# A change to a kernel

A Trainium2 kernel in Tile. Each change is traced through the code before it is run; then its result is given, and at the end why.

## The inputs

From the reference program:

~~~python
D_MODEL = 2048
BATCH = 1
SEQ = 1024
DEPTH = 1
DEC_BATCH = 8
DEC_SEQ = 8
PAST_LEN = 8192
PAGE_SIZE = 128
MIX = D_MODEL
W_A = MIX // 2
H_A = 16
HD_A = W_A // H_A
CONV_A = 4
C_LRU = 8.0
W_B = MIX // 4
CONV_B = 31
W_C = MIX // 4
H_C = 8
HD_C = W_C // H_C
CHUNK = 128
EPS = 1e-6
SPLITS = (W_A, W_A, W_B, W_B, W_B, W_C, W_C, W_C)
IN_COLS = sum(SPLITS)
kernel_name = "hybrid_lru_conformer_gmlp_decoder_step"
_first_inputs = setup_inputs
_narrow_inputs = setup_inputs
~~~

The reference program's inputs, by name, type and shape:

~~~text
x_prompt: float32 [1, 1024, 2048]
x_sample: float32 [8, 8, 2048]
c_prompt: float32 [1, 2048]
c_sample: float32 [8, 2048]
state_lru_conv: float32 [1, 8, 3, 1024]
state_lru_h: float32 [1, 8, 1024]
state_ccm_conv: float32 [1, 8, 30, 512]
norm_g: float32 [1, 2048]
w_ada: float32 [1, 2048, 6144]
b_ada: float32 [1, 6144]
w_in: float32 [1, 2048, 5120]
conv_a_w: float32 [1, 4, 1024]
conv_a_b: float32 [1, 1024]
lru_wa: float32 [1, 16, 64, 64]
lru_ba: float32 [1, 1024]
lru_wi: float32 [1, 16, 64, 64]
lru_bi: float32 [1, 1024]
lru_lam: float32 [1, 1024]
conv_b_w: float32 [1, 31, 512]
conv_b_b: float32 [1, 512]
ln_b_g: float32 [1, 512]
ln_b_b: float32 [1, 512]
ln_c_g: float32 [1, 512]
ln_c_b: float32 [1, 512]
gmlp_ws: float32 [1, 8, 128, 128]
gmlp_bs: float32 [1, 8, 128]
w_out: float32 [1, 2048, 2048]
final_g: float32 [2048]
~~~

## The kernel

This version passes the check below.

~~~python
from contextlib import ExitStack
import concourse.bass as bass
import concourse.tile as tile
from concourse import mybir
from concourse.masks import make_identity
from concourse._compat import with_exitstack
F32 = mybir.dt.float32
F32R = mybir.dt.float32r
AF = mybir.ActivationFunctionType
ALU = mybir.AluOpType
PSUM = bass.MemoryType.PSUM
P = 128
KT = 16
EPS = 1e-6
T0 = 512
NS = 64
T1 = T0 + NS
TM = T1
VEC = {}
_off = 0
for _n, _w in (("norm_g", 16), ("b_ada", 48), ("caw", 32), ("cab", 8), ("lba", 8), ("lbi", 8),
               ("lam", 8), ("cbw", 124), ("cbb", 4), ("lbg", 4), ("lbb", 4), ("lcg", 4),
               ("lcb", 4), ("fg", 16), ("h0", 64), ("sxa", 192), ("sglu", 960)):
    VEC[_n] = (_off, _w)
    _off += _w
NV = _off
XA, GA, GLA, GLB, GB, UU, VV, GC = 0, 8, 16, 20, 24, 28, 32, 36
IN_GROUP = [VV, VV + 1, VV + 2, VV + 3, GLB, GLA]
IN_SINGLE = ([GLB + 1, GLA + 1, GC, GC + 1, UU, UU + 1, UU + 2, UU + 3, GC + 2, GC + 3]
             + [GLB + 2, GLA + 2, XA, XA + 1, GA, GLB + 3, GLA + 3, XA + 2, GA + 1, XA + 3, GA + 2,
                XA + 4, GA + 3, XA + 5, GA + 4, GB, XA + 6, GA + 5, GB + 1, XA + 7, GA + 6, GB + 2,
                GB + 3, GA + 7])
OUT_K = [12, 13, 14, 15, 0, 1, 2, 3, 4, 8, 5, 9, 6, 10, 11, 7]
N_GRP = 6
N_OUT1 = 10
@with_exitstack
def decoder_layer(ctx: ExitStack, tc: tile.TileContext, a):
    nc = tc.nc
    cpool = ctx.enter_context(tc.tile_pool(name="cpool", bufs=1))
    xp = ctx.enter_context(tc.tile_pool(name="xp", bufs=17))
    mp = ctx.enter_context(tc.tile_pool(name="mp", bufs=16))
    sp_ = ctx.enter_context(tc.tile_pool(name="sp", bufs=4))
    wp = ctx.enter_context(tc.tile_pool(name="wp", bufs=2))
    stp = ctx.enter_context(tc.tile_pool(name="stp", bufs=2))
    pmm = ctx.enter_context(tc.tile_pool(name="pmm", bufs=3, space=PSUM))
    pmi = ctx.enter_context(tc.tile_pool(name="pmi", bufs=2, space=PSUM))
    HP = 4000
    def mi(name):
        return pmi.tile([P, 512], F32, tag="mi", name=name)
    vec = cpool.tile([P, NV], F32, name="vec")
    cT = cpool.tile([P, KT, 9], F32, name="cT")
    nc.sync.dma_start(cT, a["cT"])
    def vs(n, i=None, w=1):
        o, k = VEC[n]
        if i is None:
            return vec[:, o:o + k]
        return vec[:, o + i * w:o + (i + 1) * w]
    ident = cpool.tile([P, P], F32, name="ident")
    make_identity(nc, ident)
    sel = cpool.tile([P, 9], F32, name="sel")
    nc.vector.tensor_tensor(sel[0:18, :], ident[0:18, 0:9], ident[0:18, 9:18], op=ALU.add)
    one_d = cpool.tile([P, P], F32, name="one_d")
    nc.gpsimd.memset(one_d, 1.0 / 2048.0)
    one_c = cpool.tile([P, P], F32, name="one_c")
    nc.gpsimd.memset(one_c, 1.0 / 512.0)
    adam = cpool.tile([P, 48, 9], F32, name="adam")
    bs = cpool.tile([P, 4, P], F32, name="bs")
    sp8 = cpool.tile([P, 8], F32, name="sp8")
    nsp8 = cpool.tile([P, 8], F32, name="nsp8")
    car_xa = cpool.tile([P, 8, 3], F32, name="car_xa")
    car_h = cpool.tile([P, 8], F32, name="car_h")
    car_glu = cpool.tile([P, 4, 30], F32, name="car_glu")
    hs_out = cpool.tile([P, 8, 8], F32, name="hs_out")
    cs = cpool.tile([P, KT * 18 + 110], F32R, name="cs")
    nc.gpsimd.memset(car_xa, 0.0)
    nc.gpsimd.memset(car_h, 0.0)
    nc.gpsimd.memset(car_glu, 0.0)
    def split(raw, hi, lo):
        nc.scalar.copy(hi, raw)
        nc.vector.tensor_tensor(lo, raw, hi.bitcast(F32), op=ALU.subtract)
    def load_w(src, n):
        with tc.high_priority(HP):
            raw = wp.tile([P, 1024], F32, tag="wr", name="w_raw", bufs=3)
            nc.sync.dma_start(raw[:, :n], src)
            hi = wp.tile([P, 1024], F32R, tag="wh", name="w_hi")
            lo = wp.tile([P, 1024], F32R, tag="wl", name="w_lo")
            split(raw[:, :n], hi[:, :n], lo[:, :n])
        return hi, lo
    def small_w(src, rows, mask):
        raw = wp.tile([P, 256], F32, tag="sr", name="s_raw")
        n = src.shape[-1]
        nc.sync.dma_start(raw[0:rows, :n], src)
        if mask:
            v3 = raw[0:rows, :n].rearrange("p (a b) -> p a b", a=2)
            nc.gpsimd.affine_select(v3, v3, pattern=[[0, 2], [1, n // 2]], compare_op=ALU.is_ge,
                                    fill=0.0, base=0, channel_multiplier=-1)
        hi = wp.tile([P, 256], F32R, tag="sh", name="s_hi")
        lo = wp.tile([P, 256], F32R, tag="sl", name="s_lo")
        split(raw[0:rows, :n], hi[0:rows, :n], lo[0:rows, :n])
        return hi, lo
    def mm3(out, wh, wl, xh, xl, start, stop):
        nc.tensor.matmul(out, wh, xh, start=start, stop=False)
        nc.tensor.matmul(out, wh, xl, start=False, stop=False)
        nc.tensor.matmul(out, wl, xh, start=False, stop=stop)
    sg = cpool.tile([P, KT, 9], F32, name="sg")
    nc.scalar.activation(sg, cT, AF.Sigmoid)
    nc.vector.tensor_tensor(sg, sg, cT, op=ALU.mult)
    nc.gpsimd.memset(cs[:, KT * 18:].bitcast(F32), 0.0)
    cs3 = cs[:, :KT * 18].rearrange("p (k n) -> p k n", n=18)
    nc.scalar.copy(cs3[:, :, 0:9], sg)
    nc.vector.tensor_tensor(cs3[:, :, 9:18], sg, cs3[:, :, 0:9].bitcast(F32), op=ALU.subtract)
    def ada_chunk(n):
        ps = pmm.tile([P, 2, 512], F32, tag="mm", name="ps_ada")[:, 0, :]
        for b in range(8):
            hi, lo = load_w(a["w_ada"][n, b], 1024)
            for j in range(2):
                k = 2 * b + j
                st = cs[:, k * 18:k * 18 + P]
                nc.tensor.matmul(ps, st, hi[:, j * 512:(j + 1) * 512], start=(k == 0), stop=False)
                nc.tensor.matmul(ps, st, lo[:, j * 512:(j + 1) * 512], start=False, stop=(k == 15))
        ada_fin(n, ps)
    def ada_fin(n, ps):
        with tc.high_priority(HP):
            rows = sp_.tile([P, 512], F32, tag="xr", name="rows")
            nc.scalar.copy(rows[0:18, :], ps[0:18, :])
            pt = mi("ps_adat")
            for j in range(4):
                nc.tensor.matmul(pt[:, j * 9:(j + 1) * 9], rows[0:18, j * P:(j + 1) * P],
                                 sel[0:18, :], start=True, stop=True)
            dst = adam[:, n * 4:n * 4 + 4, :]
            o = VEC["b_ada"][0] + n * 4
            nc.vector.tensor_tensor(dst, pt[:, 0:36].rearrange("p (a b) -> p a b", b=9),
                                    vec[:, o:o + 4].unsqueeze(2).to_broadcast([P, 4, 9]), op=ALU.add)
            if 4 <= n < 8:
                o = VEC["norm_g"][0] + (n - 4) * 4
                nc.vector.scalar_tensor_tensor(
                    dst, dst, 1.0, vec[:, o:o + 4].unsqueeze(2).to_broadcast([P, 4, 9]),
                    op0=ALU.add, op1=ALU.mult)
    def halves(T):
        return [(0, 512)] if T == T0 else [(0, 288), (288, 576)]
    def rstd_of(src, T, ones, pool, tag):
        nch = T // P + (1 if T % P else 0)
        R = pool.tile([P, TM], F32, tag=tag, name="rstd", bufs=1 if tag == "R0" else None)
        pv = mi("ps_var")
        w = min(T, T0) // P
        for c in range(nch):
            n = min(P, T - c * P)
            nc.tensor.matmul(pv[0:n, c:c + 1], src[:, c * P:c * P + n], ones[:, 0:1], start=True, stop=True)
        st = stp.tile([P, 4, 8], F32, tag="st", name="st")
        v, r, q = st[:, 0, 0:nch], st[:, 1, 0:nch], st[:, 2, 0:nch]
        groups = [(P, 0, w)] + ([(T - T0, w, nch)] if nch > w else [])
        for (p, u, e) in groups:
            v, r, q = st[0:p, 0, u:e], st[0:p, 1, u:e], st[0:p, 2, u:e]
            nc.vector.tensor_scalar(v, pv[0:p, u:e], EPS, None, op0=ALU.add)
            nc.scalar.activation(q, v, AF.Sqrt)
            nc.vector.reciprocal(r, q)
            nc.vector.tensor_tensor(q, r, r, op=ALU.mult)
            nc.vector.tensor_tensor(q, q, v, op=ALU.mult)
            nc.vector.tensor_scalar(q, q, -0.5, 1.5, op0=ALU.mult, op1=ALU.add)
            nc.vector.tensor_tensor(r, r, q, op=ALU.mult)
        for (u, e) in ((0, T0), (T0, T)):
            if u == e:
                continue
            pb = mi("ps_bc")
            for c in range(u // P, (e + P - 1) // P):
                n = min(P, e - c * P)
                o = c * P - u
                nc.tensor.matmul(pb[:, o:o + n], st[0:n, 1, c:c + 1].to_broadcast([n, P]), ident[0:n, 0:n],
                                 start=True, stop=True)
            nc.scalar.copy(R[:, u:e], pb[:, 0:e - u])
        return R
    def norm_x(k, x, R, T):
        sh, sc = adam[:, k, :], adam[:, 16 + k, :]
        hi = xp.tile([P, TM], F32R, tag="xh", name="xn_hi")
        lo = xp.tile([P, TM], F32R, tag="xl", name="xn_lo")
        nc.vector.scalar_tensor_tensor(x[:, :T0], x[:, :T0], sc[:, 0:1], R[:, :T0], op0=ALU.mult, op1=ALU.mult)
        nc.scalar.activation(hi[:, :T0], x[:, :T0], AF.Identity, bias=sh[:, 0:1])
        nc.vector.scalar_tensor_tensor(lo[:, :T0], x[:, :T0], sh[:, 0:1], hi[:, :T0].bitcast(F32),
                                       op0=ALU.add, op1=ALU.subtract)
        if T > T0:
            s3 = x[:, T0:T1].rearrange("p (b l) -> p b l", l=8)
            nc.vector.tensor_tensor(x[:, T0:T1], x[:, T0:T1], R[:, T0:T1], op=ALU.mult)
            nc.vector.tensor_tensor(s3, s3, sc[:, 1:9].unsqueeze(2).to_broadcast([P, 8, 8]), op=ALU.mult)
            nc.vector.tensor_tensor(s3, s3, sh[:, 1:9].unsqueeze(2).to_broadcast([P, 8, 8]), op=ALU.add)
            nc.scalar.copy(hi[:, T0:T1], x[:, T0:T1])
            nc.vector.tensor_tensor(lo[:, T0:T1], x[:, T0:T1], hi[:, T0:T1].bitcast(F32), op=ALU.subtract)
        return hi, lo
    def pview(ps, j, T):
        return ps[:, j, :] if T == T0 else ps[:, :, :288]
    def sview(t, T):
        return t[:, :T0] if T == T0 else t[:, :T1].rearrange("p (a b) -> p a b", a=2)
    def mm_unit(ps, j, wh, wl, xh, xl, T, start, stop):
        if T == T0:
            mm3(ps[:, j, :], wh, wl, xh[:, :T0], xl[:, :T0], start, stop)
        else:
            for (h, (u, v)) in enumerate(halves(T)):
                mm3(ps[:, h, :v - u], wh, wl, xh[:, u:v], xl[:, u:v], start, stop)
    R_next = {}
    def stats_x1(tp):
        acc = tp.tile([P, TM], F32, tag="t", name="acc_x")
        for k in range(KT):
            x = sp_.tile([P, TM], F32, tag="xr", name="x_s")
            nc.sync.dma_start(x[:, :T1], a["x1"][k])
            if k == 0:
                nc.scalar.activation(acc[:, :T1], x[:, :T1], AF.Square)
            else:
                nc.scalar.activation(x[:, :T1], x[:, :T1], AF.Square)
                nc.vector.tensor_tensor(acc[:, :T1], acc[:, :T1], x[:, :T1], op=ALU.add)
        R_next["R"] = rstd_of(acc, T1, one_d, tp, "t")
    class Part:
        pass
    def run_mix(tp, part, T):
        samp = T > T0
        mx = {}
        pads = {}
        sigs = {}
        def mxt(k):
            if k not in mx:
                mx[k] = mp.tile([P, TM], F32, tag="mx", name=f"mx{k}")
            return mx[k]
        def tt(name, dt=F32):
            return tp.tile([P, TM], dt, tag="t", name=name)
        def layernorm(vsrc):
            s = tt("ln_s")
            nc.vector.tensor_tensor(s[:, :T], vsrc[0][:, :T], vsrc[1][:, :T], op=ALU.add)
            nc.vector.tensor_tensor(s[:, :T], s[:, :T], vsrc[2][:, :T], op=ALU.add)
            nc.vector.tensor_tensor(s[:, :T], s[:, :T], vsrc[3][:, :T], op=ALU.add)
            for (u, v) in halves(T):
                ps = mi("ps_mean")
                nc.tensor.matmul(ps[:, :v - u], one_c, s[:, u:v], start=True, stop=True)
                for i in range(4):
                    nc.vector.tensor_tensor(vsrc[i][:, u:v], vsrc[i][:, u:v], ps[:, :v - u], op=ALU.subtract)
            s2 = tt("ln_s2")
            nc.scalar.activation(s2[:, :T], vsrc[0][:, :T], AF.Square)
            for i in range(1, 4):
                q = tt("ln_q")
                nc.scalar.activation(q[:, :T], vsrc[i][:, :T], AF.Square)
                nc.vector.tensor_tensor(s2[:, :T], s2[:, :T], q[:, :T], op=ALU.add)
            rs = rstd_of(s2, T, one_c, tp, "t")
            for i in range(4):
                nc.vector.tensor_tensor(vsrc[i][:, :T], vsrc[i][:, :T], rs[:, :T], op=ALU.mult)
        def group_c():
            vt = [mxt(12 + i) for i in range(4)]
            layernorm(vt)
            for i in range(4):
                v = vt[i]
                nc.scalar.activation(v[:, :T], v[:, :T], AF.Identity, scale=vs("lcg", i), bias=vs("lcb", i))
                if samp:
                    nc.sync.dma_start(a["o_vn"][i], v[:, T0:T1])
                wh, wl = small_w(a["ws"][i], P, True)
                th = tt("tok_h", F32R)
                tl = tt("tok_l", F32R)
                pt = mi("ps_tr")
                for c in range(4):
                    nc.tensor.transpose(pt[:, c * P:(c + 1) * P], v[:, c * P:(c + 1) * P], ident)
                nc.scalar.copy(th[:, :T0], pt)
                nc.vector.tensor_tensor(tl[:, :T0], pt, th[:, :T0].bitcast(F32), op=ALU.subtract)
                if samp:
                    uh, ul = small_w(a["wss"][i], NS, True)
                    sh = tp.tile([P, P], F32R, tag="tsh", name="ts_h", bufs=1)
                    sl = tp.tile([P, P], F32R, tag="tsl", name="ts_l", bufs=1)
                    p2 = mi("ps_trs")
                    nc.tensor.transpose(p2[0:NS, 0:P], v[:, T0:T1], ident)
                    nc.scalar.copy(sh[0:NS, :], p2[0:NS, 0:P])
                    nc.vector.tensor_tensor(sl[0:NS, :], p2[0:NS, 0:P], sh[0:NS, :].bitcast(F32), op=ALU.subtract)
                for cc in range(2):
                    pm = mi("ps_mix")
                    for c in range(2):
                        q = 2 * cc + c
                        mm3(pm[:, c * 256:(c + 1) * 256], th[:, q * P:(q + 1) * P], tl[:, q * P:(q + 1) * P],
                            wh, wl, True, True)
                    for h in range(2):
                        r = slice(h * 64, (h + 1) * 64)
                        src = pm.rearrange("p (c x t) -> p c x t", c=2, x=2)[r, :, h, :]
                        dst = v[r, cc * 256:(cc + 1) * 256].rearrange("p (c t) -> p c t", c=2)
                        nc.vector.tensor_tensor(dst, src, bs[r, i:i + 1, :].to_broadcast([64, 2, P]), op=ALU.add)
                if samp:
                    p3 = mi("ps_mixs")
                    mm3(p3[:, 0:P], sh[0:NS, :], sl[0:NS, :], uh[0:NS, 0:P], ul[0:NS, 0:P], True, True)
                    for h in range(2):
                        r = slice(h * 64, (h + 1) * 64)
                        src = p3[r, h * 64:(h + 1) * 64].rearrange("p (b t) -> p b t", t=8)
                        dst = v[r, T0:T1].rearrange("p (b t) -> p b t", t=8)
                        nc.vector.tensor_tensor(dst, src, bs[r, i:i + 1, 0:8].to_broadcast([64, 8, 8]), op=ALU.add)
        def put_pad(pad, H, write):
            write(pad[:, H:H + T0] if not samp else None)
        def conv(pad, H, out, wname, bname, i):
            W = H + 1
            w = vs(wname, i, W)
            b = vs(bname, i)
            nc.vector.tensor_scalar(out[:, :T0], pad[:, 0:T0], w[:, 0:1], b, op0=ALU.mult, op1=ALU.add)
            for j in range(1, W):
                nc.vector.scalar_tensor_tensor(out[:, :T0], pad[:, j:j + T0], w[:, j:j + 1], out[:, :T0],
                                               op0=ALU.mult, op1=ALU.add)
            if samp:
                ps3 = pad[:, H + T0:].rearrange("p (b l) -> p b l", b=8)
                o3 = out[:, T0:T1].rearrange("p (b l) -> p b l", b=8)
                nc.vector.tensor_scalar(o3, ps3[:, :, 0:8], w[:, 0:1], b, op0=ALU.mult, op1=ALU.add)
                for j in range(1, W):
                    nc.vector.scalar_tensor_tensor(o3, ps3[:, :, j:j + 8], w[:, j:j + 1], o3,
                                                   op0=ALU.mult, op1=ALU.add)
        def pieces(ps, j, pad, H):
            if not samp:
                return [(ps[:, j, :], pad[:, H:H + T0], 0, T0)]
            p3 = pad[:, H + T0:].rearrange("p (b l) -> p b l", b=8)
            return [(ps[:, 0, 0:288], pad[:, H:H + 288], 0, 288),
                    (ps[:, 1, 0:224], pad[:, H + 288:H + T0], 288, T0),
                    (ps[:, 1, 224:288].rearrange("p (b l) -> p b l", b=8), p3[:, :, H:], T0, T1)]
        def hist(pad, H, car, state):
            nc.gpsimd.tensor_copy(pad[:, 0:H], car)
            if samp:
                p3 = pad[:, H + T0:].rearrange("p (b l) -> p b l", b=8)
                nc.gpsimd.tensor_copy(p3[:, :, 0:H], state.rearrange("p (b l) -> p b l", b=8))
        def new_hist(pad, H, car, state):
            nc.gpsimd.tensor_copy(car, pad[:, T0:T0 + H])
            if samp:
                p3 = pad[:, H + T0:].rearrange("p (b l) -> p b l", b=8)
                nc.gpsimd.tensor_copy(state.rearrange("p (b l) -> p b l", b=8), p3[:, :, 8:8 + H])
        def glu(i, ps, j):
            H = 30
            pad = tp.tile([P, H + T0 + 8 * (H + 8)], F32, tag="pb", name="pad_b", bufs=2)
            state = vs("sglu", i, 240)
            hist(pad, H, car_glu[:, i, :], state)
            with tc.high_priority(HP // 2):
                s = sigs.pop(i)
                for (src, dst, u, v) in pieces(ps, j, pad, H):
                    sv = s[:, u:v] if len(src.shape) == 2 else s[:, u:v].rearrange("p (b l) -> p b l", b=8)
                    nc.vector.tensor_tensor(dst, src, sv, op=ALU.mult)
            new_hist(pad, H, car_glu[:, i, :], state)
            with tc.high_priority(-300):
                conv(pad, H, mxt(8 + i), "cbw", "cbb", i)
            def ln_b():
                bt = [mxt(8 + q) for q in range(4)]
                layernorm(bt)
                for q in range(4):
                    z = bt[q]
                    s = tt("lb_s")
                    nc.scalar.activation(s[:, :T], z[:, :T], AF.Sigmoid, scale=vs("lbg", q), bias=vs("lbb", q))
                    nc.vector.tensor_scalar(z[:, :T], z[:, :T], vs("lbg", q), vs("lbb", q), op0=ALU.mult, op1=ALU.add)
                    nc.vector.tensor_tensor(z[:, :T], z[:, :T], s[:, :T], op=ALU.mult)
            if i == 3:
                defer(3, ln_b)
        def lru(i, ps, j):
            H = 3
            pad = tp.tile([P, H + T0 + 8 * (H + 8)], F32, tag="pa", name="pad_a", bufs=2)
            state = vs("sxa", i, 24)
            hist(pad, H, car_xa[:, i, :], state)
            with tc.high_priority(HP // 2):
                for (src, dst, u, v) in pieces(ps, j, pad, H):
                    nc.scalar.copy(dst, src)
            new_hist(pad, H, car_xa[:, i, :], state)
            xc = tt("xac")
            conv(pad, H, xc, "caw", "cab", i)
            xh = tt("xac_h", F32R)
            xl = tt("xac_l", F32R)
            split(xc[:, :T], xh[:, :T], xl[:, :T])
            wh, wl = small_w(a["lruw"][i], P, False)
            defer(1, lambda: lru2(i, xc, xh, xl, wh, wl))
        def lru2(i, xc, xh, xl, wh, wl):
            r = tt("gate_r")
            ig = tt("gate_i")
            for (g, dst, bn) in ((0, r, "lba"), (1, ig, "lbi")):
                for (u, v) in halves(T):
                    pg = mi("ps_gate")
                    mm3(pg[:, :v - u], wh[:, g * P:(g + 1) * P], wl[:, g * P:(g + 1) * P],
                        xh[:, u:v], xl[:, u:v], True, True)
                    nc.scalar.activation(dst[:, u:v], pg[:, :v - u], AF.Sigmoid, bias=vs(bn, i))
            th = tt("tanh")
            nc.scalar.activation(th[:, :T], r[:, :T], AF.Tanh, scale=sp8[:, i:i + 1])
            nc.scalar.activation(r[:, :T], r[:, :T], AF.Exp, scale=nsp8[:, i:i + 1])
            nc.vector.tensor_tensor(ig[:, :T], ig[:, :T], xc[:, :T], op=ALU.mult)
            nc.scalar.activation(xc[:, :T], r[:, :T], AF.Square)
            nc.vector.scalar_tensor_tensor(th[:, :T], xc[:, :T], 1.0, th[:, :T], op0=ALU.add, op1=ALU.mult)
            nc.scalar.activation(th[:, :T], th[:, :T], AF.Sqrt)
            nc.vector.tensor_tensor(ig[:, :T], ig[:, :T], th[:, :T], op=ALU.mult)
            h = mxt(i)
            nc.vector.tensor_tensor_scan(h[:, :T0], r[:, :T0], ig[:, :T0], car_h[:, i:i + 1],
                                         op0=ALU.mult, op1=ALU.add)
            nc.gpsimd.tensor_copy(car_h[:, i:i + 1], h[:, T0 - 1:T0])
            if samp:
                a0 = r[:, T0:T1].rearrange("p (b l) -> p b l", b=8)[:, :, 0]
                b0 = ig[:, T0:T1].rearrange("p (b l) -> p b l", b=8)[:, :, 0]
                tmp = tp.tile([P, 8], F32, tag="tmp8", name="tmp8", bufs=2)
                nc.vector.tensor_tensor(tmp, a0, vs("h0", i, 8), op=ALU.mult)
                nc.vector.tensor_tensor(b0, b0, tmp, op=ALU.add)
                nc.vector.memset(a0, 0.0)
                nc.vector.tensor_tensor_scan(h[:, T0:T1], r[:, T0:T1], ig[:, T0:T1], 0.0,
                                             op0=ALU.mult, op1=ALU.add)
                nc.gpsimd.tensor_copy(hs_out[:, i, :], h[:, T0:T1].rearrange("p (b l) -> p b l", b=8)[:, :, 7])
        def gated(k, pv):
            with tc.high_priority(HP // 2):
                s = tt("gsig")
                nc.scalar.activation(sview(s, T), pv, AF.Sigmoid)
                nc.vector.tensor_tensor(sview(s, T), pv, sview(s, T), op=ALU.mult)
            m = mxt(k)
            nc.vector.tensor_tensor(m[:, :T], m[:, :T], s[:, :T], op=ALU.mult)
        def finish(ct, ps, j):
            pv = pview(ps, j, T)
            if ct >= GC:
                gated(12 + ct - GC, pv)
            elif ct >= VV:
                with tc.high_priority(HP // 2):
                    nc.scalar.copy(sview(mxt(12 + ct - VV), T), pv)
                if ct == VV + 3:
                    group_c()
            elif ct >= UU:
                with tc.high_priority(HP // 2):
                    u = tt("u")
                    nc.scalar.copy(sview(u, T), pv)
                m = mxt(12 + ct - UU)
                nc.vector.tensor_tensor(m[:, :T], m[:, :T], u[:, :T], op=ALU.mult)
            elif ct >= GB:
                gated(8 + ct - GB, pv)
            elif ct >= GLB:
                with tc.high_priority(HP // 2):
                    s = tt("glu_s")
                    nc.scalar.activation(sview(s, T), pv, AF.Sigmoid)
                sigs[ct - GLB] = s
            elif ct >= GLA:
                glu(ct - GLA, ps, j)
            elif ct >= GA:
                gated(ct - GA, pv)
            else:
                lru(ct, ps, j)
        todo = []
        clock = [0]
        def defer(n, fn):
            todo.append((clock[0] + n, fn))
        def step(last=False):
            clock[0] += 1
            ready = [f for (t, f) in todo if last or t <= clock[0]]
            todo[:] = [(t, f) for (t, f) in todo if not (last or t <= clock[0])]
            for f in ready:
                f()
        part.finish = finish
        part.step = step
        part.mx = mx
    def k_group(cts, src_of, xs, T):
        n = len(cts)
        if T == T0:
            tiles = [pmm.tile([P, 2, 512], F32, tag="mm", name="ps_g") for _ in range((n + 1) // 2)]
            loc = [(tiles[c // 2], c % 2) for c in range(n)]
        else:
            loc = [(pmm.tile([P, 2, 512], F32, tag="mm", name="ps_g"), 0) for _ in range(n)]
        for k in range(KT):
            xh, xl = xs(k)
            hi, lo = load_w(src_of(k), n * P)
            for c in range(n):
                mm_unit(loc[c][0], loc[c][1], hi[:, c * P:(c + 1) * P], lo[:, c * P:(c + 1) * P],
                        xh, xl, T, k == 0, k == KT - 1)
        return loc
    def single(src, xs, T):
        ps = pmm.tile([P, 2, 512], F32, tag="mm", name="ps_s")
        for h in range(2):
            hi, lo = load_w(src[h], 1024)
            for kk in range(8):
                k = h * 8 + kk
                xh, xl = xs(k)
                mm_unit(ps, 0, hi[:, kk * P:(kk + 1) * P], lo[:, kk * P:(kk + 1) * P], xh, xl, T,
                        k == 0, k == KT - 1)
        return ps
    def out_part(tp, T, xd, yd, mx, sizes):
        conv_ = {}
        def xs(j):
            if j not in conv_:
                m = mx[OUT_K[j]]
                hi = xp.tile([P, TM], F32R, tag="xh", name="m_hi")
                lo = xp.tile([P, TM], F32R, tag="xl", name="m_lo")
                with tc.high_priority(HP // 2):
                    split(m[:, :T], hi[:, :T], lo[:, :T])
                conv_[j] = (hi, lo)
            return conv_[j]
        acc = tp.tile([P, TM], F32, tag="t", name="acc_y")
        ys = {}
        def evac(d, ps, j):
            x = sp_.tile([P, TM], F32, tag="xr", name="x_r")
            with tc.high_priority(HP // 2):
                nc.sync.dma_start(x[:, :T], xd[d])
                y = mp.tile([P, TM], F32, tag="mx", name=f"y{d}")
                g = adam[:, 32 + d, :]
                if T == T0:
                    nc.vector.scalar_tensor_tensor(y[:, :T], ps[:, j, :], g[:, 0:1], x[:, :T], op0=ALU.mult, op1=ALU.add)
                else:
                    nc.vector.scalar_tensor_tensor(y[:, 0:288], ps[:, 0, 0:288], g[:, 0:1], x[:, 0:288],
                                                   op0=ALU.mult, op1=ALU.add)
                    nc.vector.scalar_tensor_tensor(y[:, 288:T0], ps[:, 1, 0:224], g[:, 0:1], x[:, 288:T0],
                                                   op0=ALU.mult, op1=ALU.add)
                    y3 = y[:, T0:T1].rearrange("p (b l) -> p b l", b=8)
                    nc.vector.tensor_tensor(y3, ps[:, 1, 224:288].rearrange("p (b l) -> p b l", b=8),
                                            g[:, 1:9].unsqueeze(2).to_broadcast([P, 8, 8]), op=ALU.mult)
                    nc.vector.tensor_tensor(y[:, T0:T1], y[:, T0:T1], x[:, T0:T1], op=ALU.add)
            if not ys:
                nc.scalar.activation(acc[:, :T], y[:, :T], AF.Square)
            else:
                nc.scalar.activation(x[:, :T], y[:, :T], AF.Square)
                nc.vector.tensor_tensor(acc[:, :T], acc[:, :T], x[:, :T], op=ALU.add)
            ys[d] = y
        d = 0
        for n in sizes:
            loc = k_group(list(range(n)), lambda j: a["wo_g"][j][:, d * P:(d + n) * P], xs, T)
            for c in range(n):
                evac(d + c, *loc[c])
            d += n
        while d < KT:
            ps = single(a["wo_s"][d - N_GRP], xs, T)
            evac(d, ps, 0)
            d += 1
        R = rstd_of(acc, T, one_d, tp, "t")
        for d in range(KT):
            y = ys[d]
            nc.vector.scalar_tensor_tensor(y[:, :T], y[:, :T], vs("fg", d), R[:, :T], op0=ALU.mult, op1=ALU.mult)
            nc.sync.dma_start(yd[d], y[:, :T])
    apool = tc.tile_pool(name="apool", bufs=7)
    ap = apool.__enter__()
    x0 = []
    acc0 = ap.tile([P, T0], F32, tag="acc0", name="acc0", bufs=1)
    for k in range(KT):
        x = mp.tile([P, TM], F32, tag="mx", name=f"x0_{k}")
        nc.sync.dma_start(x[:, :T0], a["x0"][k])
        x0.append(x)
    for k in range(KT):
        x = x0[k]
        if k == 0:
            nc.scalar.activation(acc0, x[:, :T0], AF.Square)
        else:
            sq = sp_.tile([P, TM], F32, tag="xr", name="x_sq")
            nc.scalar.activation(sq[:, :T0], x[:, :T0], AF.Square)
            nc.vector.tensor_tensor(acc0, acc0, sq[:, :T0], op=ALU.add)
    nc.sync.dma_start(vec, a["vec"])
    xn = {}
    gt = [pmm.tile([P, 2, 512], F32, tag="mm", name="ps_g") for _ in range(3)]
    def k_step(k):
        hi, lo = load_w(a["wi_g"][k], N_GRP * P)
        xh, xl = xn[k]
        for c in range(N_GRP):
            mm_unit(gt[c // 2], c % 2, hi[:, c * P:(c + 1) * P], lo[:, c * P:(c + 1) * P],
                    xh, xl, T0, k == 0, k == KT - 1)
    ada_ps = {}
    def ada_block(n, b):
        if b == 0:
            ada_ps[n] = mi("ps_ada")
        ps = ada_ps[n]
        with tc.high_priority(HP):
            raw = ap.tile([P, 1024], F32, tag="ar", name="w_raw")
            nc.sync.dma_start(raw, a["w_ada"][n, b])
            hl = []
            for j in range(2):
                hi = xp.tile([P, TM], F32R, tag="xh", name="ada_hi")
                lo = xp.tile([P, TM], F32R, tag="xl", name="ada_lo")
                split(raw[:, j * 512:(j + 1) * 512], hi[:, :512], lo[:, :512])
                hl.append((hi, lo))
        for j in range(2):
            k = 2 * b + j
            st = cs[:, k * 18:k * 18 + P]
            nc.tensor.matmul(ps, st, hl[j][0][:, :512], start=(k == 0), stop=False)
            nc.tensor.matmul(ps, st, hl[j][1][:, :512], start=False, stop=(k == 15))
        if b == 7:
            ada_fin(n, ps)
    for i in range(4):
        for s_ in range(4):
            for q in range(4):
                f = 4 * s_ + q
                ada_block(i if f < 8 else 4 + i, f % 8)
            if i > 0:
                k_step(4 * (i - 1) + s_)
        with tc.high_priority(HP):
            if i == 0:
                R0 = rstd_of(acc0, T0, one_d, ap, "R0")
            for q in range(4 * i, 4 * i + 4):
                xn[q] = norm_x(q, x0[q], R0, T0)
    for k in range(12, 16):
        k_step(k)
    loc = [(gt[c // 2], c % 2) for c in range(N_GRP)]
    nc.sync.dma_start(bs, a["bs"])
    apool.__exit__(None, None, None)
    tp = ctx.enter_context(tc.tile_pool(name="tp", bufs=10, reuse_waits="tile"))
    lam = vs("lam")
    sw = [cpool.tile([P, 8], F32, name=f"sw{i}") for i in range(4)]
    nc.vector.tensor_scalar(sw[0], lam, -1.0, None, op0=ALU.mult)
    nc.vector.tensor_tensor(sw[0], sw[0], lam, op=ALU.max)
    nc.scalar.activation(sw[1], sw[0], AF.Exp, scale=-1.0)
    nc.vector.tensor_scalar(sw[2], sw[1], 2.0, None, op0=ALU.add)
    nc.vector.reciprocal(sw[2], sw[2])
    nc.vector.tensor_tensor(sw[1], sw[1], sw[2], op=ALU.mult)
    nc.vector.tensor_tensor(sw[2], sw[1], sw[1], op=ALU.mult)
    nc.vector.tensor_scalar(sw[3], sw[2], 1.0 / 17.0, 1.0 / 15.0, op0=ALU.mult, op1=ALU.add)
    for n in (13, 11, 9, 7, 5, 3, 1):
        nc.vector.tensor_tensor(sw[3], sw[3], sw[2], op=ALU.mult)
        nc.vector.tensor_scalar(sw[3], sw[3], 1.0 / n, None, op0=ALU.add)
    nc.vector.tensor_tensor(sw[3], sw[3], sw[1], op=ALU.mult)
    nc.vector.tensor_scalar(sw[0], lam, -1.0, 0.0, op0=ALU.mult, op1=ALU.max)
    nc.vector.scalar_tensor_tensor(sp8, sw[3], 2.0, sw[0], op0=ALU.mult, op1=ALU.add)
    nc.vector.tensor_scalar(sp8, sp8, 8.0, None, op0=ALU.mult)
    nc.vector.tensor_scalar(nsp8, sp8, -1.0, None, op0=ALU.mult)
    part = Part()
    run_mix(tp, part, T0)
    for c, ct in enumerate(IN_GROUP):
        part.finish(ct, *loc[c])
    for n, ct in enumerate(IN_SINGLE):
        ps = single(a["wi_s"][n], lambda k: xn[k], T0)
        part.step()
        part.finish(ct, ps, 0)
        if n in (4, 8, 12, 16):
            ada_chunk(7 + n // 4)
        if n == 20:
            stats_x1(tp)
    part.step(True)
    out_part(tp, T0, a["x0"], a["y0"], part.mx, [6])
    R1 = R_next["R"]
    xn1 = {}
    def xs1(k):
        if k not in xn1:
            x = sp_.tile([P, TM], F32, tag="xr", name="x_n")
            with tc.high_priority(HP // 2):
                nc.sync.dma_start(x[:, :T1], a["x1"][k])
                xn1[k] = norm_x(k, x, R1, T1)
        return xn1[k]
    part = Part()
    run_mix(tp, part, T1)
    for g in range(2):
        loc = k_group(IN_GROUP[3 * g:3 * g + 3], lambda k: a["wi_g"][k][:, g * 384:(g + 1) * 384], xs1, T1)
        for c in range(3):
            part.finish(IN_GROUP[3 * g + c], *loc[c])
    for n, ct in enumerate(IN_SINGLE):
        ps = single(a["wi_s"][n], xs1, T1)
        part.step()
        part.finish(ct, ps, 0)
    part.step(True)
    nc.sync.dma_start(a["o_xa_p"], car_xa)
    nc.sync.dma_start(a["o_h_p"], car_h)
    nc.sync.dma_start(a["o_glu_p"], car_glu)
    nc.sync.dma_start(a["o_xa_s"], vs("sxa"))
    nc.sync.dma_start(a["o_glu_s"], vs("sglu"))
    nc.sync.dma_start(a["o_h_s"], hs_out)
    out_part(tp, T1, a["x1"], a["y1"], part.mx, [3, 3])
_OUTS = [("y0", (KT, P, T0)), ("y1", (KT, P, T1)), ("o_xa_p", (P, 8, 3)), ("o_h_p", (P, 8)),
         ("o_glu_p", (P, 4, 30)), ("o_xa_s", (P, 192)), ("o_h_s", (P, 8, 8)), ("o_glu_s", (P, 960)),
         ("o_vn", (4, P, NS))]
def _layout(inp):
    import numpy as np
    g = {k: np.asarray(v) for k, v in inp.items()}
    f = np.float32
    def cm(v, n):
        return v.reshape(n, P).T
    d = {}
    xT = np.ascontiguousarray(g["x_prompt"][0].T).reshape(KT, P, 1024)
    sT = np.ascontiguousarray(g["x_sample"].reshape(NS, 2048).T).reshape(KT, P, NS)
    d["x0"] = xT[:, :, :512]
    d["x1"] = np.concatenate([xT[:, :, 512:], sT], axis=2)
    c = np.concatenate([g["c_prompt"], g["c_sample"]], axis=0)
    d["cT"] = c.T.reshape(KT, P, 9).transpose(1, 0, 2)
    d["w_ada"] = g["w_ada"][0].reshape(8, 2, P, 12, 512).transpose(3, 0, 2, 1, 4).reshape(12, 8, P, 1024)
    w = g["w_in"][0].reshape(KT, P, 40, P)
    d["wi_g"] = w[:, :, IN_GROUP, :].reshape(KT, P, N_GRP * P)
    d["wi_s"] = (w[:, :, IN_SINGLE, :].reshape(2, 8, P, len(IN_SINGLE), P)
                 .transpose(3, 0, 2, 1, 4).reshape(len(IN_SINGLE), 2, P, 1024))
    w = g["w_out"][0].reshape(KT, P, 16, P)[OUT_K]
    d["wo_g"] = w[:, :, :N_GRP, :].reshape(KT, P, N_GRP * P)
    d["wo_s"] = (w[:, :, N_GRP:, :].reshape(2, 8, P, N_OUT1, P)
                 .transpose(3, 0, 2, 1, 4).reshape(N_OUT1, 2, P, 1024))
    parts = [cm(g["norm_g"][0], 16), cm(g["b_ada"][0], 48),
             g["conv_a_w"][0].reshape(4, 8, P).transpose(2, 1, 0).reshape(P, 32),
             cm(g["conv_a_b"][0], 8), cm(g["lru_ba"][0], 8), cm(g["lru_bi"][0], 8), cm(g["lru_lam"][0], 8),
             g["conv_b_w"][0].reshape(31, 4, P).transpose(2, 1, 0).reshape(P, 124),
             cm(g["conv_b_b"][0], 4), cm(g["ln_b_g"][0], 4), cm(g["ln_b_b"][0], 4),
             cm(g["ln_c_g"][0], 4), cm(g["ln_c_b"][0], 4), cm(g["final_g"], 16),
             g["state_lru_h"][0].reshape(8, 8, P).transpose(2, 1, 0).reshape(P, 64),
             g["state_lru_conv"][0].reshape(8, 3, 8, P).transpose(3, 2, 0, 1).reshape(P, 192),
             g["state_ccm_conv"][0].reshape(8, 30, 4, P).transpose(3, 2, 0, 1).reshape(P, 960)]
    d["vec"] = np.concatenate(parts, axis=1)
    lw = np.zeros((8, P, 2, P), f)
    for h in range(16):
        r = slice((h % 2) * 64, (h % 2) * 64 + 64)
        lw[h // 2, r, 0, r] = g["lru_wa"][0, h]
        lw[h // 2, r, 1, r] = g["lru_wi"][0, h]
    d["lruw"] = lw.reshape(8, P, 256)
    ws = g["gmlp_ws"][0]
    d["ws"] = ws.reshape(4, 2, P, P).transpose(0, 3, 1, 2).reshape(4, P, 256)
    wss = np.zeros((4, NS, 2, NS), f)
    for h in range(8):
        for b in range(8):
            s = slice(8 * b, 8 * b + 8)
            wss[h // 2, s, h % 2, s] = ws[h, :8, :8].T
    d["wss"] = wss.reshape(4, NS, 128)
    d["bs"] = np.repeat(g["gmlp_bs"][0].reshape(4, 2, 1, P), 64, axis=2).transpose(1, 2, 0, 3).reshape(P, 4, P)
    return {k: np.ascontiguousarray(v, dtype=f) for k, v in d.items()}
def kernel(**inputs):
    import numpy as np
    import concourse.bacc as _bacc
    from concourse.bass_utils import run_bass_kernel_spmd as _run
    arrays = _layout(inputs)
    nc = _bacc.Bacc("TRN2", target_bir_lowering=False, num_devices=1)
    args = {}
    for name, v in arrays.items():
        args[name] = nc.dram_tensor(name, v.shape, F32, kind="ExternalInput").ap()
    for name, shape in _OUTS:
        args[name] = nc.dram_tensor(name, shape, F32, kind="ExternalOutput").ap()
    with tile.TileContext(nc) as tc:
        decoder_layer(tc, args)
    r = _run(nc, [arrays], core_ids=[0]).results[0]
    y0 = r["y0"].reshape(2048, T0)
    y1 = r["y1"].reshape(2048, T1)
    yp = np.ascontiguousarray(np.concatenate([y0, y1[:, :T0]], axis=1).T)[None]
    ys = np.ascontiguousarray(y1[:, T0:].T).reshape(8, 8, 2048)
    def cc(v):
        return np.ascontiguousarray(v)
    xap = cc(r["o_xa_p"].transpose(2, 1, 0)).reshape(1, 1, 3, 1024)
    hp = cc(r["o_h_p"].T).reshape(1, 1, 1024)
    glp = cc(r["o_glu_p"].transpose(2, 1, 0)).reshape(1, 1, 30, 512)
    xas = cc(r["o_xa_s"].reshape(P, 8, 8, 3).transpose(2, 3, 1, 0)).reshape(1, 8, 3, 1024)
    hs = cc(r["o_h_s"].transpose(2, 1, 0)).reshape(1, 8, 1024)
    gls = cc(r["o_glu_s"].reshape(P, 4, 8, 30).transpose(2, 3, 1, 0)).reshape(1, 8, 30, 512)
    vn = cc(r["o_vn"].reshape(4, P, 8, 8).transpose(2, 3, 0, 1)).reshape(1, 8, 8, 512)
    return yp, ys, xap, hp, glp, xas, hs, gls, vn
~~~

## The check

Each version is built for the chip and then run in the instruction-level simulator with its race detector on. The run must end, and the outputs must be finite and agree with the reference within bounds. A version can fail by a data race, a semaphore race, a deadlock, NaN or inf, wrong values, a read of memory that it has not written, or a refusal by the build. The simulator fills memory that was never written with NaN and refuses most reads of bytes that still belong to an earlier tile. Tile gives a tile its slot at its first write; tiles of one tag take their slots in the order in which the code first writes them, while other ready work may be reordered; a deadlock over slots is found when the kernel is built.

## Change 1, to the kernel above

~~~diff
--- before.py
+++ after.py
@@ -49,7 +49,8 @@
         return pmi.tile([P, 512], F32, tag="mi", name=name)
     vec = cpool.tile([P, NV], F32, name="vec")
     cT = cpool.tile([P, KT, 9], F32, name="cT")
-    nc.sync.dma_start(cT, a["cT"])
+    with tc.high_priority():
+        nc.sync.dma_start(cT, a["cT"])
     def vs(n, i=None, w=1):
         o, k = VEC[n]
         if i is None:
@@ -102,13 +103,14 @@
         nc.tensor.matmul(out, wh, xh, start=start, stop=False)
         nc.tensor.matmul(out, wh, xl, start=False, stop=False)
         nc.tensor.matmul(out, wl, xh, start=False, stop=stop)
-    sg = cpool.tile([P, KT, 9], F32, name="sg")
-    nc.scalar.activation(sg, cT, AF.Sigmoid)
-    nc.vector.tensor_tensor(sg, sg, cT, op=ALU.mult)
-    nc.gpsimd.memset(cs[:, KT * 18:].bitcast(F32), 0.0)
-    cs3 = cs[:, :KT * 18].rearrange("p (k n) -> p k n", n=18)
-    nc.scalar.copy(cs3[:, :, 0:9], sg)
-    nc.vector.tensor_tensor(cs3[:, :, 9:18], sg, cs3[:, :, 0:9].bitcast(F32), op=ALU.subtract)
+    with tc.high_priority():
+        sg = cpool.tile([P, KT, 9], F32, name="sg")
+        nc.scalar.activation(sg, cT, AF.Sigmoid)
+        nc.vector.tensor_tensor(sg, sg, cT, op=ALU.mult)
+        nc.gpsimd.memset(cs[:, KT * 18:].bitcast(F32), 0.0)
+        cs3 = cs[:, :KT * 18].rearrange("p (k n) -> p k n", n=18)
+        nc.scalar.copy(cs3[:, :, 0:9], sg)
+        nc.vector.tensor_tensor(cs3[:, :, 9:18], sg, cs3[:, :, 0:9].bitcast(F32), op=ALU.subtract)
     def ada_chunk(n):
         ps = pmm.tile([P, 2, 512], F32, tag="mm", name="ps_ada")[:, 0, :]
         for b in range(8):
@@ -514,19 +516,17 @@
     ap = apool.__enter__()
     x0 = []
     acc0 = ap.tile([P, T0], F32, tag="acc0", name="acc0", bufs=1)
-    for k in range(KT):
-        x = mp.tile([P, TM], F32, tag="mx", name=f"x0_{k}")
-        nc.sync.dma_start(x[:, :T0], a["x0"][k])
-        x0.append(x)
-    for k in range(KT):
-        x = x0[k]
-        if k == 0:
-            nc.scalar.activation(acc0, x[:, :T0], AF.Square)
-        else:
-            sq = sp_.tile([P, TM], F32, tag="xr", name="x_sq")
-            nc.scalar.activation(sq[:, :T0], x[:, :T0], AF.Square)
-            nc.vector.tensor_tensor(acc0, acc0, sq[:, :T0], op=ALU.add)
-    nc.sync.dma_start(vec, a["vec"])
+    def load_x0(k):
+        with tc.high_priority(HP):
+            x = mp.tile([P, TM], F32, tag="mx", name=f"x0_{k}")
+            nc.sync.dma_start(x[:, :T0], a["x0"][k])
+            x0.append(x)
+            if k == 0:
+                nc.scalar.activation(acc0, x[:, :T0], AF.Square)
+            else:
+                sq = sp_.tile([P, TM], F32, tag="xr", name="x_sq")
+                nc.scalar.activation(sq[:, :T0], x[:, :T0], AF.Square)
+                nc.vector.tensor_tensor(acc0, acc0, sq[:, :T0], op=ALU.add)
     xn = {}
     gt = [pmm.tile([P, 2, 512], F32, tag="mm", name="ps_g") for _ in range(3)]
     def k_step(k):
@@ -561,6 +561,11 @@
             for q in range(4):
                 f = 4 * s_ + q
                 ada_block(i if f < 8 else 4 + i, f % 8)
+                if i == 0:
+                    load_x0(f)
+                    if f == 3:
+                        with tc.high_priority(HP):
+                            nc.sync.dma_start(vec, a["vec"])
             if i > 0:
                 k_step(4 * (i - 1) + s_)
         with tc.high_priority(HP):
~~~

### Trace

1. The diff, in order.
   - Hunk 1 puts the `cT` DMA (SP queue, `cpool` tile [128,16,9]) under `tc.high_priority()`.
   - Hunk 2 puts `sg`, the Sigmoid, the product, the memset of the tail of `cs`, and the two writes through `cs3` under the same context. No shape or index changes.
   - Hunk 3 turns the two x0 loops into `load_x0(k)` under `high_priority(HP)`. It touches tag "mx" (16 slots), tag "xr" (4 slots) and `acc0`. It also removes the `vec` DMA from its old place.
   - Hunk 4 calls `load_x0(f)` in the `i == 0` pass after each `ada_block`, and issues the `vec` DMA at `f == 3`.

2. Hunk 1. Does anything read `cT` ahead of its DMA? The readers are `nc.scalar.activation(sg, cT, AF.Sigmoid)` and the product with `cT`, both later in the code. Priority changes the choice among ready instructions, and the read-after-write edge from the DMA stays. The wait is on the DMA's full semaphore count, which the Trainium skill's DMA page states is the only value meaning that all data landed. The tile is written once, so no later writer has to be ordered against these reads.

3. Hunk 2. Is every column of `cs` that a matmul reads still written? The tile has 16*18+110 = 398 columns.
   - The memset covers 288..397, and the two `cs3` writes cover 0..8 and 9..17 of each 18-column group, so 0..287.
   - For k = 0, `st` is columns 0..127. For k = 8 it is 144..271. For k = 15 it is 270..397.
   - All of these lie inside the written range, and the writes precede the first `ada_block` in code order.
   - The memset goes through `bitcast(F32)` on GpSimd into SBUF, which that engine can access. `sg`, still allocated under the name "sg" from `cpool`, keeps its single slot.

4. Names. `load_x0` takes `k` as a parameter and makes `x` and `sq` local. Does outer code still need an outer `x`? After the hunk, the reads are `x0[q]`, and `xs1` and `evac` make their own `x`. `x0` is appended to and never rebound, `acc0` is only written through its tile, and `HP` is set above. The names resolve.

5. Do the calls cover all sixteen tiles, once each and in index order? With i = 0, `f = 4 * s_ + q`.
   - First trips: s_=0, q=0 gives f=0, so `acc0` is initialised by the Square. f=1 makes the first `sq` and adds it.
   - Middle: s_=2, q=0 gives f=8.
   - Last: s_=3, q=3 gives f=15.
   - The guard `if i == 0` keeps the other 48 trips out. `x0[f]` is therefore tile f, and `acc0` receives 16 squares in the same order as before.

6. Is `acc0` read too early? `R0 = rstd_of(acc0, T0, one_d, ap, "R0")` comes after the `s_` loop of i = 0, so after the f = 15 addition in code order. The last of its chained DVE additions is an access that the matmuls on `src` depend on. `norm_x(q, x0[q], R0, T0)` follows, for q = 0..3. It writes `x` in place, and the Square of that tile is an earlier reader, so the write-after-read edge exists.

7. The `vec` DMA. Who reads `vec` first?
   - The calls for i = 0 are `ada_block(0, 0..7)` at f = 0..7, then `ada_block(4, 0..7)` at f = 8..15. `ada_fin` runs only at `b == 7`, so at f = 7 with n = 0 and at f = 15 with n = 4.
   - The first read is `vec[:, o:o + 4]` for b_ada at f = 7. The DMA is traced at f = 3, four blocks earlier. The norm_g read comes at f = 15.
   - Do any lines between the old place and f = 3 read it? `load_x0`, the splits and the ada matmuls do not. `rstd_of` uses the constant `EPS`. `vs(...)` calls come only after `apool` closes.
   - `hist` and `new_hist` read and write parts of `vec` much later. The DMA is not repeated, so it cannot overwrite their state.

8. Tag "xr", 4 slots. Before, the order was `sq` 1..15 and then `rows`. Now it is `sq` 1..6, `rows` for n=0 (in `ada_block` at f=7), `sq` 7..14, `rows` for n=4, `sq` 15. Can `sq` 7 wait behind `rows` in a cycle?
   - The first write of `rows` needs `ps`, hence the 32 matmuls of n = 0. These need `cs`, the raw tiles and the xh/xl splits, and nothing from x0, `acc0` or a later `sq`.
   - Each `sq` frees its slot after its DVE addition, which needs only the preceding additions. For `sq` 5 to take a slot, `sq` 1 must have been added, and that addition has no dependence on `rows`.
   - `rows` frees its slot after four small matmuls into `pt`. No edge runs back, so no cycle exists here.

9. Tag "mi", 2 PSUM slots, in code order: `ps_ada` 0, `ps_adat` 0, `ps_ada` 4, `ps_adat` 4, then `ps_var`. The third tile needs the release of the first, which follows the `rows` copy. The fourth can take the slot of the second, which is freed after the addition that reads `vec`. Could that addition wait on a DMA queued behind something that needs it? In code order `vec` follows raw tile 3 on SP, and "ar" has 7 slots, so raw tiles 0..6 need no release. The `vec` DMA waits on no slot and no earlier reader. It therefore does not depend on the addition.

10. Tags "mx" and "xh"/"xl". "mx" holds exactly x0_0..x0_15 in 16 slots, so no x0 load waits for a release. The next "mx" tile comes from `mxt` after all `norm_x` calls. "xh" and "xl" have 17 slots. i = 0 starts with none held by `xn`, and every block takes two and frees them after its matmuls. The x0 loads take none, so the xh/xl sequence is as in the old code. At i = 3 twelve are held, leaving five for blocks of two.

11. Could raised priority place an x0 Square or addition on ACT or DVE ahead of a split that it depends on, blocking the in-order queue? An x0 Square depends on its DMA and perhaps an "xr" slot, and step 8 shows that the slot depends at worst on `rows` 0 and its matmuls. Those need splits of blocks 0..7, all traced before `sq` 7, and a scheduler that gives slots to first writes in code order has issued `rows` 0 before `sq` 7. The queue therefore advances.

12. Legality and space. No operand changes engine or memory: Square reads and writes SBUF on ACT, the addition is DVE on SBUF, and the DMAs touch only DRAM and SBUF. No pool gets another buffer or a wider tile. PSUM stays at three two-bank tiles and two single banks, which is 8 banks. `tc.high_priority()` without an argument is a form whose definition is not printed; nothing on the printed lines contradicts it.

13. Weighing. No fault was met. The riskiest new access is the b_ada read of `vec` in `ada_fin` at f = 7, and it is closed by `if f == 3:` with the DMA traced four blocks earlier. The second is the interleaving of `sq` with `rows` in four slots, closed by the absence of any x0 input to the ada matmuls. The remaining doubt is the default argument of `high_priority` and its effect on scheduling. The forecast is that the version passes.

Verdict before the run: it passes the check (chance of passing: 94 in 100).

### Result

The version passed the check.

## Why change 1 passed

A near version read memory that it had not written, or went out of bounds:

~~~text
RuntimeError: Attempt to read data for sbuf tensor vec_79 (id: 6) accessed memory that's uninitialized
~~~

From that version to this one:

~~~diff
--- before.py
+++ after.py
@@ -564,5 +564,5 @@
                 if i == 0:
                     load_x0(f)
-                    if f == 7:
+                    if f == 3:
                         with tc.high_priority(HP):
                             nc.sync.dma_start(vec, a["vec"])
~~~

The easiest place to break was the moved `vec` DMA. The first reader of `vec` is the addition with `b_ada` in `ada_fin`, called from `ada_block` under `if b == 7`. In the pass with i = 0 the first such call is `ada_block(0, 7)`, at f = 7. Within one trip the code runs `ada_block(...)`, then `load_x0(f)`, then the `vec` test.

With `if f == 3:` the DMA is traced after block 3 and before blocks 4 to 7, so the read in `ada_fin(0, ps)` gets a read-after-write edge. The high priority reorders only ready work and does not drop that edge.

The near version had `if f == 7:`, so its DMA came after `ada_block(0, 7)` of the same trip. The addition was traced with no earlier writer, and the simulator reported `vec_79` as `uninitialized`. The message does not name the reading instruction, but the `b_ada` addition is the only read of `vec` traced before the DMA in that version. The rule comes from the code and the message: Tile orders a read after writes that stand earlier in the code, and the simulator fills unwritten memory with NaN and refuses a read of it like this addition's.

The rest holds. `load_x0(f)` runs for f = 0 to 15 before `rstd_of(acc0, ...)`. The four "xr" slots carry no cycle: the ada matmuls take no data from x0, and each "xr" tile waits only for tiles that stand earlier in the code.

On a chip. No chip run of this version is shown, and a pass in the simulator leaves that open.

The trace in hindsight. The forecast was right. Step 7 decided it: it found the first read of `vec` at f = 7 and the DMA at f = 3, four blocks earlier.

Step 8 says an addition "needs only the preceding additions"; it also needs its own Square and x0 DMA, and the Square needs an "xr" slot, which from `sq` 7 on is taken after `rows` of n = 0. Step 8 also leaves out that `rows` of n = 0 is the seventh "xr" tile in four slots, so its first write waits for additions of earlier `sq` tiles, and so for x0; that path runs only to earlier tiles and closes no cycle. Step 11 says the slot "depends at worst on `rows` 0"; by step 8's own order `sq` 15 is first written after `rows` of n = 4, so it follows blocks 8 to 15 too. Those take no data from x0, though `ps_ada` of n = 4 waits for the "mi" slot that the copy into `rows` of n = 0 frees; this too runs only to earlier tiles.

Step 12 left the default argument of `high_priority` open, as its definition is not printed. The pass settles that it is accepted and that no slot deadlock arises in this build.

To carry over. When a load is moved into a loop that also holds its first reader, find the trip and the position within the trip of that read, and check that the load is traced before it.
